# A change to a kernel

A Trainium2 kernel in Tile. Each change is traced through the code before it is run; then its result is given, and at the end why.

## The inputs

From the reference program:

~~~python
D_MODEL = 1024
BATCH = 1
SEQ = 1024
DEPTH = 1
CHUNK = 64
SUB = 16
N_SUB = CHUNK // SUB
EPS = 1e-6
A_HEADS = 8
A_DK = 128
A_KEY = A_HEADS * A_DK
A_DV = D_MODEL // A_HEADS
B_HEADS = 4
B_KEY = D_MODEL // 2
B_DK = B_KEY // B_HEADS
B_DV = D_MODEL // B_HEADS
B_RANK = 16
B_GATE_NORM = 16.0
C_HEADS = 8
C_DK = 128
C_KEY = C_HEADS * C_DK
C_DV = D_MODEL // C_HEADS
C_CONV = 4
C_QKV = 2 * C_KEY + D_MODEL
D_FF = 4 * D_MODEL
N_BRANCH = 3
SPLITS = (A_KEY, A_KEY, D_MODEL, D_MODEL,
          B_KEY, B_KEY, D_MODEL, B_RANK, D_MODEL,
          C_QKV, C_HEADS, C_HEADS, D_MODEL,
          N_BRANCH * D_MODEL)
N_IN = 2 * A_KEY + 2 * D_MODEL + 2 * B_KEY + 2 * D_MODEL + B_RANK + C_QKV + 2 * C_HEADS + D_MODEL + N_BRANCH * D_MODEL
_first_inputs = first_inputs
_narrow_inputs = first_inputs
D_MIX = D_MODEL
HEAD_DIM = 64
A_WIDTH = 3 * D_MIX // 8
A_HEADS_2 = A_WIDTH // HEAD_DIM
A_BLOCK = 128
B_WIDTH = 3 * D_MIX // 8
B_HEADS_2 = B_WIDTH // HEAD_DIM
def setup_inputs(seed=0):
    out = dict(first_inputs(seed))
    for name, value in second_inputs(seed + 1).items():
        if name != "x":
            out[name + "_2"] = value
    return out
def setup_inputs(seed=0):
    import zlib
    import numpy as np
    out = dict(_drawn_inputs(seed))
    spreads = {}
    factors = {'norm_mix_g_2': 8.0,
     'a_v_norm_g_2': 8.0,
     'a_spatial_w_2': 2.679,
     'a_spatial_b_2': 8.0,
     'b_conv_b_2': 8.0,
     'b_rg_w_2': 8.0,
     'b_rg_b_2': 64.0,
     'b_ig_w_2': 7.202,
     'b_ig_b_2': 64.0,
     'b_lambda_2': 4.785,
     'c_a_re_2': 64.0,
     'c_a_im_2': 39.048,
     'c_log_dt_2': 6.667,
     'c_b_re_2': 58.112,
     'c_b_im_2': 59.992,
     'c_c_re_2': 57.696,
     'c_c_im_2': 60.248,
     'c_glu_w_2': 7.092,
     'c_glu_b_2': 8.0,
     'mix_out_norm_g_2': 8.0,
     'norm_ffn_g_2': 8.0,
     'router_group_w_2': 4.708,
     'router_group_b_2': 8.0,
     'router_expert_w_2': 5.799,
     'router_expert_b_2': 64.0,
     'expert_w_gate_2': 4.708,
     'expert_w_up_2': 4.353,
     'expert_w_down_2': 4.366,
     'final_norm_g_2': 8.364}
    for name, (base, spread) in spreads.items():
        noise = np.random.default_rng([zlib.crc32(name.encode()), seed]).standard_normal(out[name].shape)
        drawn = base * np.exp(spread * noise) if base else spread * noise
        out[name] = jnp.asarray(drawn.astype(out[name].dtype))
    for name, factor in factors.items():
        out[name] = (out[name] * factor).astype(out[name].dtype)
    return out
~~~

## The kernel

This version passes the check below. Parts that the changes do not touch are left out, as marked.

~~~python
import math
from contextlib import ExitStack
import concourse.bass as bass
import concourse.tile as tile
from concourse import mybir
from concourse._compat import with_exitstack
import concourse._compat as _compat
def _quiet(msg, *args, **kwargs):
    pass
_compat.warn_once_per_call_stack = _quiet
_compat.log.warn_once_per_call_stack = _quiet
F32 = mybir.dt.float32
F32R = mybir.dt.float32r
I32 = mybir.dt.int32
U32 = mybir.dt.uint32
AF = mybir.ActivationFunctionType
OP = mybir.AluOpType
AX = mybir.AxisListType
PSUM = bass.MemoryType.PSUM
DRAM = bass.MemoryType.DRAM
POOL = mybir.EngineType.Pool
PE = mybir.EngineType.PE
T = 1024
D = 1024
NT = 8
EPS = 1e-6
PASSES = ((0, 0), (0, 1), (1, 0))
ORDER = [4 * g + j for j in range(4) for g in range(4)]
def bcast_rows(ap, n, parts=128):
    return bass.AP(tensor=ap.tensor, offset=ap.offset, ap=[[0, parts], [1, n]])
class Kern:
    PRI, PRC = 4000, 8000
    AHEAD = 6
# ... lines 34 to 40 stand in the diff
        s.ctx, s.tc, s.nc, s.A, s.out, s.dbg = ctx, tc, tc.nc, A, out, dbg or {}
        s.clk = 0.0
        s.cst = ctx.enter_context(tc.tile_pool(name="cst", bufs=1))
        s.dr = ctx.enter_context(tc.tile_pool(name="dr", bufs=1, space=DRAM))
        s.pp = ctx.enter_context(tc.tile_pool(name="pp", bufs=1, space=PSUM))
    def emit(s, name, ap, view=None):
# ... lines 47 to 63 left out
        return s.pp.tile([128, 512], F32, name="pl", tag="pl", bufs=2)
# ... lines 65 to 68 left out
    def consts(s):
        nc, cst = s.nc, s.cst
        with s.pool("cw") as w:
            fi = w.tile([128, 128], I32, name="fi")
            nc.gpsimd.iota(fi, pattern=[[1, 128]], base=0, channel_multiplier=0)
            pi = w.tile([128, 128], I32, name="pi")
            nc.gpsimd.iota(pi, pattern=[[0, 128]], base=0, channel_multiplier=1)
            xo = w.tile([128, 128], I32, name="xo")
            nc.vector.tensor_tensor(xo, fi, pi, op=OP.bitwise_xor)
            xf = w.tile([128, 128], F32, name="xf")
            nc.vector.tensor_copy(xf, xo)
            df = w.tile([128, 128], I32, name="df")
            nc.gpsimd.iota(df, pattern=[[1, 128]], base=0, channel_multiplier=-1)
# ... lines 82 to 92 left out
            nc.scalar.copy(s.oner, one)
# ... lines 94 to 97 left out
            for h in (1, 2, 4, 8, 16):
# ... lines 99 to 101 left out
                nc.vector.scalar_tensor_tensor(m, xf, float(2 * h), a, op0=OP.is_lt, op1=OP.mult)
# ... lines 103 to 105 left out
    def rsqrt(s, out, in_, scale, eps, n):
        nc = s.nc
        nc.vector.tensor_scalar(out, in_, scale, eps, op0=OP.mult, op1=OP.add)
        nc.gpsimd.tensor_tensor(out, out, s.mhalf[:out.shape[0], :n], op=OP.pow)
    def split(s, dst, src, n):
        s.nc.scalar.copy(dst[:, 0], src)
        s.nc.vector.tensor_sub(dst[:, 1], src, dst[:, 0].bitcast(F32))
    def piece(s, parts, k, at=None):
# ... lines 114 to 119 left out
        if at is None:
            at = s.wp, "wh", 3
        if isinstance(at, tuple):
            wp, tag, bufs = at
            w = wp.tile([128, 2, 512], F32R, name="wh", tag=tag, bufs=bufs)
        else:
            w = at
        rv = raw.rearrange("p (k n) -> p k n", k=k)[:, :, :off]
        wv = w.rearrange("p a (k n) -> p a k n", k=k)[:, :, :, :off]
        with s.tc.high_priority(s.PRI):
            s.nc.scalar.copy(wv[:, 0], rv)
            s.nc.vector.tensor_sub(wv[:, 1], rv, wv[:, 0].bitcast(F32))
        return w.rearrange("p a (k n) -> p a k n", k=k)
    def wcols(s, ap, *ranges, at=(None,) * 4):
        v = ap.rearrange("(k p) n -> p k n", p=128)
        return [s.piece([v[:, 2 * kp:2 * kp + 2, a:a + n] for a, n in ranges], 2, at[kp])
                for kp in range(4)]
    def run(s, gen):
        for _ in gen:
            pass
    def g_dense_ch(s, hT, W, evac, ths=(0, 1), ns=(0, 1)):
        acc = {}
        for kp in range(4):
            for n in ns:
                for th in ths:
# ... lines 145 to 147 left out
                    for k in range(2):
                        for i, (a, b) in enumerate(PASSES):
# ... lines 150 to 157 left out
    def g_dense_tok(s, hT, W, evac, tps=range(4)):
        acc = {}
        for kp in range(4):
            for tp in tps:
# ... lines 162 to 164 left out
                for j in range(2):
                    t = 2 * tp + j
                    for k in range(2):
                        for i, (a, b) in enumerate(PASSES):
# ... lines 169 to 188 left out
    def drive(s, blocks, queues):
        cur, state = None, [None] * len(queues)
        while True:
            best, moved = None, False
            for n, q in enumerate(queues):
                if state[n] is None:
                    if not q:
                        continue
                    state[n] = [q.pop(0), s.clk, None]
                st = state[n]
                if st[2] is not None:
                    if not st[2]():
                        continue
                    st[1:] = [max(st[1], s.clk), None]
                if st[1] > s.clk:
                    best = st[1] if best is None else min(best, st[1])
                    continue
                w = next(st[0], False)
                if w is False:
# ... lines 208 to 212 left out
            if moved:
                continue
            if cur is None:
                for i, (ok, fn) in enumerate(blocks[:s.AHEAD]):
                    if ok is None or ok():
# ... lines 218 to 220 left out
            if cur is not None:
                if next(cur, False) is False:
                    cur = None
            elif best is not None:
# ... lines 225 to 228 left out
    def to_T(s, src, dst, t4):
        nc = s.nc
        for g in range(2):
            pt = s.psl()
            for k in range(4):
                nc.tensor.transpose(pt[:, k * 128:(k + 1) * 128],
                                    src[:, (4 * g + k) * 128:(4 * g + k + 1) * 128], s.ident)
            pv = pt.rearrange("p (k t) -> p k t", k=4)
            hi = dst[:, 0, 4 * g:4 * g + 4, t4 * 128:(t4 + 1) * 128]
            nc.scalar.copy(hi, pv)
            nc.vector.tensor_sub(dst[:, 1, 4 * g:4 * g + 4, t4 * 128:(t4 + 1) * 128], pv,
                                 hi.bitcast(F32))
    def phase0(s, hT):
        nc, A = s.nc, s.A
        g = s.wk.tile([128, D], F32, name="gain0", tag="Gc", bufs=1)
        nc.scalar.dma_start(g, bcast_rows(A["ln_mix_pre"], D))
        x = A["x"][0].rearrange("(t p) d -> t p d", p=128)
        def norm(t):
            xt = (s.wc, s.wk)[t % 2].tile([128, D], F32, name="xt", tag=("wc", "ia")[t % 2], bufs=3)
            nc.sync.dma_start(xt, x[t])
            h = s.wc.tile([128, D], F32, name="h0", tag="ic", bufs=4)
            r = s.wk.tile([128, 1], F32, name="r0", tag="css", bufs=3)
            nc.scalar.activation(h, xt, AF.Square, accum_out=r)
            s.rsqrt(r, r, 1.0 / D, EPS, 1)
# ... lines 253 to 255 left out
        for t in range(NT):
            nxt = norm(t + 1) if t < NT - 1 else None
# ... lines 258 to 283 left out
    def units(s, hT, w_in, yT_d):
# ... lines 285 to 289 left out
        on = s.on
# ... lines 291 to 295 left out
        def gate(key, tag, off_g, off_m, onorm):
# ... lines 297 to 306 left out
        def first():
            free["ic"] -= 2
            free["ia"] -= 3
            P = P0
            W1 = s.wcols(w_in, (O["c_q"], 128), (O["c_k"], 128),
                         at=(V0[:, 0], V0[:, 1], (s.wk, "wa", 2), (s.wk, "wa", 2)))
# ... lines 313 to 329 left out
        for j in range(4):
            for hh in range(2):
                h = 2 * j + hh
                P = dict(h=h, j=j, hh=hh) if h else P0
# ... lines 334 to 378 left out
    def params1(s):
        nc, A, cst = s.nc, s.A, s.c1
        wk = s.wk
        rows = s.wc.tile([108, 128], F32, name="prow", tag="oc", bufs=1)
# ... lines 383 to 407 left out
        s.on = {}
# ... lines 409 to 412 left out
    def small1(s, hT, w_in, QB):
# ... lines 414 to 450 left out
        nc.scalar.activation(u, u, AF.Exp, scale=-1.0)
# ... lines 452 to 476 left out
        s.rows = s.dr.tile([2, 64, 128], F32, name="rows")
# ... lines 478 to 487 left out
    def decay_b(s):
# ... lines 489 to 493 left out
        for h in range(4):
# ... lines 495 to 497 left out
            for th in range(2):
# ... lines 499 to 501 left out
                mn.append(wk.tile([128, 512], F32, name="gmn", tag="tmp2", bufs=2))
# ... lines 503 to 527 left out
    def finish(s, y, po, cs, dv, G, gc, rho, osc, first):
# ... lines 529 to 533 left out
        nc.vector.tensor_reduce(ss[:, :n], sq[:, :n * dv].rearrange("p (c d) -> p c d", c=n),
                                axis=AX.X, op=OP.add)
# ... lines 536 to 552 left out
        if not first:
            yv = y[:, cs[0]:cs[0] + n, gc:gc + dv]
            nc.gpsimd.tensor_add(yv, yv, tmp[:, :n * dv].rearrange("p (c d) -> p c d", c=n))
    def gla(s, qkf, key, j, vc, dv, gc, osc, first, flush):
# ... lines 557 to 643 left out
        V = s.V
        S = None
        n = 512 // dv
        last = key == ("B", 3)
# ... lines 648 to 678 left out
        V = wk.tile([128, 8, 256], F32, name="V", tag="V", bufs=1)
# ... lines 680 to 728 left out
                o = wk.tile([128, 512], F32, name="yo", tag="te", bufs=s.B_TE)
# ... lines 730 to 737 left out
        nc.scalar.activation(acc, R, AF.Copy, scale=s.cw[:, 3, ci:ci + 1])
# ... lines 739 to 758 left out
    def tok_ss(s, src, keep, ss):
        nc, wk = s.nc, s.wk
        for g in range(2):
# ... lines 762 to 768 left out
            nc.vector.tensor_reduce(ss[:, 4 * g:4 * g + 4], sq.rearrange("p (c d) -> p c d", c=4),
                                    axis=AX.X, op=OP.add)
            yield s.W_T + (0.5 if keep is not None else 0.0)
    def prep_c(s, P):
# ... lines 773 to 779 left out
        be = s.wc.tile([128, 8, 128], F32, name="be", tag="be", bufs=1)
        nc.scalar.dma_start(be.rearrange("p c i -> p (c i)"), bcast_rows(s.rows[1, h * 8], T))
        E = s.wc.tile([128, 8, 128], F32, name="E", tag="E", bufs=1)
# ... lines 783 to 823 left out
    def prep_v(s, P):
        nc, wk = s.nc, s.wk
        h, v = P["h"], P["v"]
        P["B"] = B = s.wc.tile([128, 8, 128], F32, name="Bv", tag="wc", bufs=3)
# ... lines 828 to 835 left out
    def base_inverse(s):
# ... lines 837 to 840 left out
        X = s.wc.tile([128, 8, 32], F32, name="Xt", bufs=1)
# ... lines 842 to 853 left out
    def inverse(s, P):
# ... lines 855 to 859 left out
        X = s.wc.tile([128, 8, 128], F32, name="X", tag="br", bufs=1)
# ... lines 861 to 978 left out
        xt = pool.tile([128, D], F32, name="xr", tag="xr", bufs=2)
# ... lines 980 to 991 left out
    def phase2(s, yT_d, x1_d):
        nc, tc, A = s.nc, s.tc, s.A
        w = A["w_out"][0].rearrange("(k p) n -> p k n", p=128)
        yv = yT_d.rearrange("(k p) t -> p k t", p=128)
# ... lines 996 to 1025 left out
    def phase3(s, hT, x1_d, x2_d):
# ... lines 1027 to 1030 left out
        with s.pool("p3", "right") as pl, s.pool("p3a") as pa:
# ... lines 1032 to 1059 left out
            def rows(fb, nh, at=None):
                return [s.piece([dv[:, 2 * fb + k:2 * fb + k + 1, nh * 512:(nh + 1) * 512]], 1, at)
                        for k in range(2)]
            with s.pool("p3w", "right") as pw:
                at = ((pw, "wu", 8),) * 4
                s.dense_halves(hT, [expand(0, at), expand(1, at)])
            acc = pa.tile([128, 8, D], F32, name="acc")
            for fb in range(16 - s.LATE):
                if fb > 1:
                    s.dense_ch(hT, *expand(fb))
                for nh in range(2):
                    P = rows(fb, nh)
# ... lines 1072 to 1079 left out
            with s.pool("p3b") as pb:
                gp = s.gain(pb, "ln_mlp_post")
                gn = s.gain(pb, "norm_mix_g_2")
                P = [[rows(fb, nh, (pb, "wd", 4 * s.LATE - 2) if nh == 0 or fb < 15 else None)
# ... lines 1084 to 1099 left out
    def s5_tables(s, pl):
        nc, A, cst = s.nc, s.A, s.cst
        V = nc.vector
        src = pl.tile([8, 3, 2, 64], F32, name="s5src")
# ... lines 1104 to 1114 left out
        are, aim, dt = k[:, 0], k[:, 1], k[:, 2]
# ... lines 1116 to 1119 left out
        V.tensor_scalar(t, th, 0.15915494309189535, None, op0=OP.mult)
        V.tensor_scalar(t, t, 12582912.0, None, op0=OP.add)
        V.tensor_scalar(t, t, 12582912.0, None, op0=OP.subtract)
# ... lines 1123 to 1126 left out
        nc.scalar.activation(sh, th, AF.Sin, scale=0.5)
        nc.scalar.activation(em, ex, AF.Tanh, scale=0.5)
        nc.scalar.activation(t, ex, AF.Exp)
        V.scalar_tensor_tensor(em, t, 1.0, em, op0=OP.add, op1=OP.mult)
        s.r8 = cst.tile([128, 8], F32, name="r8")
        nc.scalar.activation(s.r8, ex, AF.Exp, scale=8.0)
        V.tensor_mul(c1, sh, sh)
        V.tensor_scalar(c1, c1, -2.0, None, op0=OP.mult)
        P = pl.tile([128, 2, 9, 8], F32, name="s5P")
        re1, im1 = k[:, 14], k[:, 15]
        V.scalar_tensor_tensor(re1, c1, 1.0, em, op0=OP.add, op1=OP.mult)
        V.tensor_add(re1, re1, c1)
        V.scalar_tensor_tensor(im1, em, 1.0, sn, op0=OP.add, op1=OP.mult)
# ... lines 1140 to 1161 left out
        B = pl.tile([128, 4, 8, 16], F32, name="s5B")
# ... lines 1163 to 1206 left out
        for g4 in range(4):
            ps = s.psl()
            for gi in range(4):
                g = g4 * 4 + gi
                gg, q = divmod(g, 8)
# ... lines 1212 to 1248 left out
    def phase4(s, hT, x2_d, x3_d, hn_d, next_pools):
        nc, tc, A = s.nc, s.tc, s.A
        pl = s.p4
# ... lines 1252 to 1257 left out
        def load_cols(name, n, k=1):
            t = pl.tile([128, k, n], F32, name=name.replace("_2", "p"))
            for i in range(k):
                src = A[name][0] if k == 1 else A[name][0][i]
                nc.scalar.dma_start(t[:, i], src.rearrange("(m p) -> p m", p=128))
            return t
        first = [e9("w9", F32R).rearrange("p a b c -> p (a b c)")[:, :2048]
                 .rearrange("p (n a c) -> p n a c", n=2, a=2) for _ in range(3)]
        first = [(f[:, 0], f[:, 1]) for f in first]
# ... lines 1267 to 1344 left out
        for e in range(2):
            src = A["a_spatial_b_2"][0]
# ... lines 1347 to 1411 left out
    def s5_front(s, pl, t4, e, cx):
        nc = s.nc
        V = nc.vector
# ... lines 1415 to 1420 left out
        X = e("s5X").rearrange("p a q n -> p (a q n)")[:, :2048].rearrange("p (g n) -> p g n", g=16)
        src = cxp_d.rearrange("g (q c) s n -> s c (g q) n", c=16)
# ... lines 1423 to 1452 left out
        V.tensor_tensor_scan(U[0], Rf, a, 0.0, op0=OP.mult, op1=OP.add)
        V.tensor_tensor_scan(U[1], Rf, b, 0.0, op0=OP.mult, op1=OP.add)
# ... lines 1455 to 1465 left out
        def back(dcol, glb):
# ... lines 1467 to 1473 left out
            y_d = s.dr.tile([8, 16, 16, 128], F32, name="s5y_d")
            for g4 in range(4):
                ps = s.psl()
                for gi in range(4):
                    g = g4 * 4 + gi
                    gg, q = divmod(g, 8)
                    o = ps[:, gi * 128:(gi + 1) * 128]
                    x = slice(gg * 64, gg * 64 + 64)
# ... lines 1482 to 1486 left out
                yo = pl.tile([128, 4, 128], F32, name="s5yo", tag="q2", bufs=3)
                nc.scalar.copy(yo, ps.rearrange("p (g n) -> p g n", g=4))
                nc.scalar.dma_start(y_d.rearrange("s c g n -> (s c) g n")[:, g4 * 4:g4 * 4 + 4], yo)
# ... lines 1490 to 1492 left out
            for g in range(2):
                yc = t4("s5yc")
                ycv = yc.rearrange("p (s n) -> p s n", s=8)
                for q in range(8):
                    nc.scalar.dma_start(ycv[q * 16:(q + 1) * 16],
                                        y_d.rearrange("s c g n -> g c s n")[g * 8 + q])
# ... lines 1499 to 1502 left out
                yg.append(yc)
            out = []
            for n in range(2):
                y = t4("s5out")
                yv = y.rearrange("p (n s) -> p s n", s=8)
                for th in range(2):
# ... lines 1509 to 1514 left out
                    nc.scalar.activation(tt, ps, AF.Tanh, scale=0.5, bias=glb[:, 0, n:n + 1])
                    V.scalar_tensor_tensor(yv[:, th * 4:(th + 1) * 4],
# ... lines 1517 to 1519 left out
                out.append(y)
            return out
        yield back
    def project(s, t4, e9, yA, yB, yC, x2_d, x3_d, hn_d, next_pools):
        nc, tc, A, pl = s.nc, s.tc, s.A, s.p4
        V = nc.vector
# ... lines 1526 to 1541 left out
        V.tensor_reduce(fold, s.ident.rearrange("p (j c) -> p c j", j=4)[:, :20], axis=AX.X, op=OP.add)
        lg = s.mo.tile([128, 8, 20], F32, name="lg")
        rn = pl.tile([128, 8], F32, name="rn")
        yT = [s.htile("y2T") for _ in range(2)]
        xv = x2_d.rearrange("(t p) d -> t p d", p=128)
        o1 = []
        def normed(Y, k0, scale, mul):
            acc = t4("ysq")
            for i, y in enumerate(Y):
# ... lines 1551 to 1558 left out
            r = pl.tile([128, 8], F32, name="yr", bufs=3)
            s.rsqrt(r, ps[:, :8], scale, EPS, 8)
            if mul != 1.0:
                V.tensor_scalar(r, r, mul, None, op0=OP.mult)
            for k, y in enumerate(Y, k0):
                for th in range(2):
                    x = slice(th * 512, (th + 1) * 512)
                    hi = yT[th][:, 0, k]
                    nc.scalar.activation(hi, y[:, x], AF.Copy, scale=g[:, k:k + 1])
# ... lines 1568 to 1572 left out
        def add(o, ps, r, t):
            with tc.high_priority(s.PRI):
                V.scalar_tensor_tensor(o, ps, r[:, t:t + 1], o, op0=OP.mult, op1=OP.add)
        def partial(ks, r):
            for cb in range(4):
                x = slice(cb * 256, (cb + 1) * 256)
                acc = [s.psd() for _ in range(4)]
                for kk in (ks[:2], ks[2:]):
                    if not kk:
                        continue
                    W = s.piece([w[:, kk[0]:kk[-1] + 1, x]], len(kk))
                    for t in range(8):
                        o = acc[t // 2][:, t % 2 * 256:(t % 2 + 1) * 256]
                        for n, k in enumerate(kk):
                            for i, (a, b) in enumerate(PASSES):
# ... lines 1588 to 1594 left out
        for t in range(8):
            o1.append(t4("o1"))
# ... lines 1597 to 1600 left out
        PA = [e9("pA", F32R).rearrange("p a b c -> p (a b c)")[:, :2048]
              .rearrange("p (n a c) -> p n a c", n=2, a=2) for _ in range(3)]
# ... lines 1603 to 1608 left out
        nc.scalar.dma_start(gn, bcast_rows(A["norm_ffn_g_2"], D))
        s.route_consts()
        H = {}
        def norm(t):
            with tc.high_priority(s.PRI):
                x = o1[t]
                nc.sync.dma_start(x3_d.rearrange("(t p) d -> t p d", p=128)[t], x)
# ... lines 1616 to 1618 left out
                s.rsqrt(rn[:, t:t + 1], ss, 1.0 / D, EPS, 1)
                V.scalar_tensor_tensor(h, x, rn[:, t:t + 1], gn, op0=OP.mult, op1=OP.mult)
                nc.sync.dma_start(hn_d.rearrange("(t p) d -> t p d", p=128)[t], h)
        def turn(t):
            with tc.high_priority(s.PRI):
                x, hT = o1[t], t4("hnT").rearrange("p (k t) -> p k t", k=8)
                for gg in range(2):
                    pt = s.psl()
                    for k in range(4):
                        nc.tensor.transpose(pt[:, k * 128:(k + 1) * 128],
                                            x[:, (4 * gg + k) * 128:(4 * gg + k + 1) * 128], s.ident)
                    nc.scalar.copy(hT[:, 4 * gg:4 * gg + 4], pt.rearrange("p (k t) -> p k t", k=4))
            H[t] = hT
        L = {}
        def logits(t):
            with tc.high_priority(s.PRI):
# ... lines 1635 to 1640 left out
                nc.scalar.copy(L[t], ps[:, :128])
# ... lines 1642 to 1647 left out
        def tl(name, *shape, dt=F32):
            n = math.prod(shape)
            if off[1] is None or off[0] + n > 1024:
# ... lines 1651 to 1655 left out
            if len(shape) > 1:
                k = dict(zip("abc", shape))
# ... lines 1658 to 1660 left out
        with tc.manual_schedule(engines={PE}):
            for t in range(10):
                if t < 8:
                    x = o1[t]
                    for nh in range(2):
                        ps = s.psd()
                        for k in range(3):
                            for i, (a, b) in enumerate(PASSES):
# ... lines 1669 to 1673 left out
                    if t >= 2:
                        logits_sum(t - 2)
                        if t - 2 in (s.ROUTE - 1, s.ROUTE + 1):
                            next(early)
# ... lines 1678 to 1686 left out
    def route_consts(s):
        nc, mo = s.nc, s.mo
        def iota(name, n, pattern, base, mul):
            t = mo.tile([128, n], F32, name=name)
            nc.gpsimd.iota(t, pattern=pattern, base=base, channel_multiplier=mul,
                           allow_small_or_imprecise_dtypes=True)
            return t
        s.iof = iota("iof", 128, [[1, 128]], 0, 0)
        s.tokf = iota("tokf", 16, [[1024, 2], [128, 8]], 1, 1).rearrange("p (i t) -> p i t", i=2)
        s.taken = mo.tile([128, 16], F32, name="taken")
# ... lines 1697 to 1702 stand in the diff
        n = hi - lo
        io = s.iof[:, None, :16]
        i4 = io[:, :, :4].to_broadcast([128, n, 4])
        scr = tl("rscr", n, 4)
        sc1 = tl("rsc1", n)
        def first_max(x, mx, oh):
            V.tensor_reduce(mx, x, axis=AX.X, op=OP.max)
            V.tensor_tensor(scr, x, mx[:, :, None].to_broadcast([128, n, 4]), op=OP.is_lt)
            V.scalar_tensor_tensor(scr, scr, 8.0, i4, op0=OP.mult, op1=OP.add)
            V.tensor_reduce(sc1, scr, axis=AX.X, op=OP.min)
# ... lines 1713 to 1720 left out
        V.tensor_reduce(gw, ge, axis=AX.X, op=OP.add)
# ... lines 1722 to 1727 left out
        V.tensor_reduce(es, pr.rearrange("p t (g e) -> p t e g", g=4), axis=AX.X, op=OP.add)
# ... lines 1729 to 1732 left out
        OH = [tl("OH", n, 16) for _ in range(2)]
        for oh, o in zip(OH, (o1, o2)):
# ... lines 1735 to 1748 left out
        if hi == 8:
            nc.tensor.matmul(ps[:, 128:144], s.ones, C[:, n], start=True, stop=True,
                             skip_group_check=True)
            s.cnt = s.mo.tile([128, 16], I32, name="cnt")
            V.tensor_copy(s.cnt, ps[:, 128:144])
            s.form = s.mo.tile([128, 16], I32, name="form")
# ... lines 1755 to 1763 left out
        dq = tl("dq", 2, n, dt=I32)
        df = tl("destf", 2, n)
        for i in range(2):
            V.tensor_mul(pr, OH[i], rk)
            V.tensor_reduce(df[:, i], pr, axis=AX.X, op=OP.add)
        V.tensor_copy(dq, df)
        di = tl("di", 2, 2 * n, dt=I32)
        dv = di.rearrange("p a (i t) -> p a i t", i=2)
        V.tensor_scalar(dv[:, 0], dq, 127, None, op0=OP.bitwise_and)
# ... lines 1773 to 1790 left out
        if hi == 8:
            s.slots = s.mo.tile([128, 128], I32, name="slots")
            V.tensor_scalar(s.slots, tb, -1.0, None, op0=OP.add)
        p = tl("rp", n)
        V.tensor_sub(p, m2, m1)
        nc.scalar.activation(p, p, AF.Exp)
        V.tensor_scalar(m1, p, 1.0, None, op0=OP.add)
        V.reciprocal(m1, m1)
        V.tensor_mul(s.gate[:, 0, lo:hi], m1, gw)
        V.tensor_mul(s.gate[:, 1, lo:hi], s.gate[:, 0, lo:hi], p)
        V.tensor_reduce(p, M.rearrange("p t (g e) -> p t e g", g=4)[:, :, 3], axis=AX.X, op=OP.add)
# ... lines 1802 to 1813 stand in the diff
        for kind, q, *i in list(s.at)[len(P):n]:
            late = len(P) % sum(s.B_RW) >= s.B_RW[0]
            i = i[0] if i else 0
            k = 4 if kind == "w" and i < 4 else 2
# ... lines 1818 to 1826 stand in the diff
                      for w in ("expert_w_gate_2", "expert_w_up_2")]
            elif kind == "w":
                vs = [rows("expert_w_down_2", ORDER[q])[:, 2 * i - 8:2 * i - 6]]
            n1 = t.shape[-1] // max(len(vs), 1)
            for j, v in enumerate(vs):
                if after is not None:
                    s.nc.vector.tensor_copy(t[:, 0, j * n1:j * n1 + 1], after[:, 0:1])
                s.nc.sync.dma_start(t[..., j * n1:(j + 1) * n1], v)
            P.append(t)
    def part(s, *k):
        return s.parts[s.at[k]]
    def weight(s, q, i):
        if i < 16:
            return s.part("w", q, i // 4)[:, i % 4]
        k, nh = divmod(i - 16, 2)
        return s.part("w", q, 4 + k // 2)[:, k % 2, nh * 512:(nh + 1) * 512]
    def moe(s, hn_d, x3_d, y_d):
# ... lines 1844 to 1857 stand in the diff
                nc.scalar.activation(junk, x, AF.Square, accum_out=rs)
                s.rsqrt(rs, rs, 1.0 / D, EPS, 1)
            def put(x, idx):
                d = nc.gpsimd.indirect_dma_start(
                    out=s.out, out_offset=bass.IndirectOffsetOnAxis(ap=idx, axis=0), in_=x,
                    in_offset=None, bounds_check=T - 1, oob_is_err=False)
# ... lines 1864 to 1879 stand in the diff
                    out=x, out_offset=None, in_=hn_d, in_offset=bass.IndirectOffsetOnAxis(
                        ap=(ifull if full else ia)[:n, o:o + 1], axis=0),
                    **({} if full else dict(bounds_check=T - 1, oob_is_err=False)))
            def gather(e, b, tag, bufs):
                x = pl.tile([128, D], F32, name="xg", tag=tag, bufs=bufs)
                fetch(e, b, x, True)
                return x
            def turn(x, xT):
                for g in range(2):
# ... lines 1889 to 1894 left out
                    nc.scalar.copy(hi, pv)
                    V.tensor_sub(xT[:, 1, 4 * g:4 * g + 4], pv, hi.bitcast(F32))
            def turn_half(x, xT, p):
                pt = s.psl()
                for k in range(8):
                    nc.tensor.transpose(pt[:, k * 64:(k + 1) * 64], x[p:p + 64, k * 128:(k + 1) * 128],
                                        s.ident[p:p + 64, p:p + 64])
                pv = pt.rearrange("p (k t) -> p k t", k=8)
                nc.scalar.copy(xT[:, :, :64], pv)
                V.tensor_sub(xT[:, :, 64:], pv, xT[:, :, :64].bitcast(F32))
            def cut(q, i):
# ... lines 1906 to 1945 stand in the diff
                        h = pl.tile([128, 10, 64], F32R, name="ehH", tag="ehH", bufs=1)
                        nc.scalar.copy(h[:, 4::5], s.ident.rearrange("p (a t) -> p a t", a=2))
                    else:
                        h = pl.tile([128, 2, 4, 128], F32R, name="ehT", tag="ehT", bufs=2)
                    B.append((xT, b, half, h, []))
                def bank(half, w):
                    return s.psd() if alone or not half else (s.pss, s.pst)[w]()
                def piece(i):
                    return ring[i % s.B_PC]
                def done(i):
# ... lines 1956 to 1958 left out
                    elif nxt is not None:
                        cut(nxt, n - 24)
                    for f in steps.get(i, ()):
                        f()
                def gate_up(blk, fh, k):
                    xT, _, half, _, P = blk
                    w = piece(8 * fh + k)
                    if len(P) == fh:
                        P.append(bank(half, fh))
                    if half:
# ... lines 1969 to 1971 left out
                    else:
                        for i, (a, c) in enumerate(PASSES):
                            nc.tensor.matmul(P[fh], xT[:, a, k], w[:, c], start=(k == 0 and i == 0),
                                             stop=(k == 7 and i == 2))
                def unit(blk, fh):
                    _, _, half, hT, P = blk
                    with tc.high_priority(s.PRI):
                        g, u = P[fh][:, :256], P[fh][:, 256:]
                        if half:
                            t = pl.tile([128, 512], F32, name="th", tag="yoh", bufs=1)
                            nc.scalar.copy(t[:, :256], g)
                            V.tensor_copy(t[:, 256:], u)
                        else:
                            t = pl.tile([128, 256], F32, name="et", tag="et", bufs=3)
                            nc.scalar.activation(t, g, AF.Tanh, scale=0.5)
                            V.scalar_tensor_tensor(t, t, 1.0, g, op0=OP.add, op1=OP.mult)
                            V.scalar_tensor_tensor(t, t, 0.5, u, op0=OP.mult, op1=OP.mult)
                    def turned():
# ... lines 1990 to 1994 left out
                        if half:
# ... lines 1996 to 2000 left out
                            nc.scalar.activation(y, g, AF.Tanh, scale=0.5)
# ... lines 2002 to 2004 left out
                        hi, lo = [hT[:, 5 * fh + i:5 * fh + i + 3:2] if half else hT[:, i, 2 * fh:2 * fh + 2]
                                  for i in range(2)]
                        nc.scalar.copy(hi, pv)
# ... lines 2008 to 2012 left out
                for blk in B:
                    for k in range(s.LEAD):
                        gate_up(blk, 0, k)
                        if blk is B[-1]:
                            done(k)
                turns = []
                for i in range(s.LEAD, 16):
                    if i == 8:
                        turns = [unit(blk, 0) for blk in B[::-1]]
                    for blk in B:
# ... lines 2023 to 2026 left out
                turns = [unit(blk, 1) for blk in B[::-1]]
                tail()
                Q = [[] for _ in B]
                def down(j, k, nh):
                    _, _, half, hT, _ = B[j]
                    if len(Q[j]) == nh:
                        Q[j].append(bank(half, nh))
                    w = piece(16 + 2 * k + nh)
                    for i, (a, c) in enumerate(PASSES):
                        r = 2 * k + k // 2 + a
                        h = hT[:, r:r + 2].rearrange("p a t -> p (a t)") if half else hT[:, a, k]
                        nc.tensor.matmul(Q[j][nh], h, w[:, c], start=(k == 0 and i == 0),
                                         stop=(k == 3 and i == 2))
                for n, (k, nh) in enumerate(((0, 0), (1, 0), (0, 1), (1, 1), (2, 0), (2, 1), (3, 0), (3, 1))):
                    for j in range(len(B)):
                        down(j, k, nh)
# ... lines 2043 to 2072 stand in the diff
            X = [X[0] + [pl.tile([128, D], F32, name=f"xg1{i}"), xg2] for i in range(2)]
            def fetch_all(q):
                e, xs = ORDER[q], X[q % 2]
                form[q] = nc.values_load(s.form[0:1, e:e + 1], min_val=0, max_val=4)
                c = cnt[q] = nc.values_load(s.cnt[0:1, e:e + 1], min_val=0, max_val=1024)
                fetch(e, 0, xs[0], q < 2)
                for i in tc.Switch({POOL: form[q]}, 5) if q >= 2 else (0,):
# ... lines 2080 to 2088 left out
                turn(X[q % 2][0], XT)
            nop = lambda: None
            with tc.manual_schedule(engines={POOL, PE}):
                fetch_all(0)
                s.load(sum(s.B_RW), X[0][0])
                ready(0)
# ... lines 2095 to 2101 stand in the diff
                        fetch_all(q + 1)
                    c = cnt[q]
                    e = ORDER[q]
                    b0 = (XT, 0, False, nop)
                    b1 = (XT1, 1, False, lambda: turn(X[q % 2][1], XT1))
                    def later(b, last):
                        xs = [gather(e, b + i, "yo2", 2) for i in range(2)]
                        body(q, [(XT, b, False, lambda: turn(xs[0], XT)),
                                 (XT1, b + 1, False, lambda: turn(xs[1], XT1))],
                             nxt if last else q, tail if last else nop)
# ... lines 2112 to 2118 left out
                    def run(*specs):
                        return lambda: body(q, specs, nxt, tail)
                    def half(xT, i):
                        return xT, i, True, lambda: turn_half(X[q % 2][i], xT, 64 * (q % 2) if i == 2 else 0)
                    forms = (many, run(b0, b1, half(XT2, 2)), run(b0, b1), run(b0, half(XTH, 1)), run(b0))
                    for i in tc.Switch(form[q], 5):
                        forms[i]()
# ... lines 2126 to 2135 stand in the diff
            s.wp = ds.enter_context(s.pool("wp"))
            s.hp = ds.enter_context(s.pool("hp"))
            yT_d = s.phase1()
            s.second(ds, yT_d, x1_d, x2_d, x3_d, hn_d, y_d)
    def second(s, ds, yT_d, x1_d, x2_d, x3_d, hn_d, y_d):
        with ExitStack() as es:
            s.mo = es.enter_context(s.pool("mo", "right"))
# ... lines 2143 to 2153 stand in the diff
                s.load(s.EARLY)
            with s.pool("p4e", "right") as s.p4e, s.pool("p4", "right") as s.p4:
                s.phase4(hT, x2_d, x3_d, hn_d, next_pools)
            s.rw.append(es.enter_context(s.pool("rwb")))
            s.moe(hn_d, x3_d, y_d)
_INS = [
# ... lines 2160 to 2168 left out
def kernel(**inputs):
# ... lines 2170 to 2174 left out
    for name in _INS:
        a = _np.ascontiguousarray(inputs[name])
        arrays[f"in_{name}_dram"] = a
        args[name] = nc.dram_tensor(f"in_{name}_dram", a.shape, mybir.dt.from_np(a.dtype),
                                    kind="ExternalInput").ap()
    out = nc.dram_tensor("out_0_dram", (1, T, D), F32, kind="ExternalOutput").ap()
# ... lines 2181 to 2185 left out
~~~

## The check

Each version is built for the chip and then run in the instruction-level simulator with its race detector on. The run must end, and the outputs must be finite and agree with the reference within bounds. A version can fail by a data race, a semaphore race, a deadlock, NaN or inf, wrong values, a read of memory that it has not written, or a refusal by the build. The simulator fills memory that was never written with NaN and refuses most reads of bytes that still belong to an earlier tile. Tile gives a tile its slot at its first write; tiles of one tag take their slots in the order in which the code first writes them, while other ready work may be reordered; a deadlock over slots is found when the kernel is built.

## Change 1, to the kernel above

~~~diff
--- before.py
+++ after.py
@@ -34,7 +34,7 @@
     W_Q0, W_LV, W_S, W_FI, W_T, W_H, W_BI = 2.79, 2.35, 1.0, 4.5, 1.69, 1.6, 40.0
     W_FL, W_PC, W_R, W_FB, W_F0, W_D = 15.6, 16.93, 1.0, 21.76, 20.0, 5.0
     B_RAW, B_TE, LATE, B_RW, ROUTE, EARLY = 2, 2, 2, (10, 4), 4, 6
-    F_G, F_A, F_T = 5, 15, ((2, 8, 14), (10, 16, 22))
+    F_G, F_T, TILES = 5, (4, 7, 11), (0, 1, 2, 1)
     T_A, T_B, LEAD = 10, 2, 4
     POOLCUT, B_PC = (10, 13, 19, 22), 6
     def __init__(s, ctx, tc, A, out, dbg):
@@ -1697,6 +1697,9 @@
         nc.vector.memset(s.taken, 0.0)
         s.gate = mo.tile([128, 2, 8], F32, name="gate")
         s.rest = mo.tile([128, 8], I32, name="rest")
+        s.dump = mo.tile([128, 128], I32, name="dump")
+        nc.gpsimd.iota(s.dump.rearrange("p (e b) -> p e b", b=8), pattern=[[0, 16], [128, 8]], base=1,
+                       channel_multiplier=1)
     def route(s, lg, lo, hi, tl):
         nc, tc = s.nc, s.tc
         V = nc.vector
@@ -1802,12 +1805,8 @@
         V.scalar_tensor_tensor(p, p, 1024.0, s.tokf[:, 0, lo:hi], op0=OP.mult, op1=OP.add)
         V.tensor_scalar(s.rest[:, lo:hi], p, -1.0, None, op0=OP.add)
         if hi == 8:
-            gg = s.mo.tile([128, 2, 8, 2], F32, name="gg")
-            for i in range(2):
-                V.tensor_copy(gg[:, i, :, 0], s.gate[:, i])
-                V.tensor_copy(gg[:, i, :, 1], s.gate[:, 1 - i])
-            nc.sync.dma_start(s.gate_d.rearrange("(i t p) c -> p (i t) c", p=128, i=2),
-                              gg.rearrange("p i t c -> p (i t) c"))
+            nc.sync.dma_start(s.gate_d.rearrange("(i t p) c -> p (i t c)", p=128, i=2),
+                              s.gate.rearrange("p i t -> p (i t)"))
     def load(s, n, after=None):
         A, P = s.A, s.parts
         rows = lambda name, e: A[name][0][e].rearrange("(k p) n -> p k n", p=128)
@@ -1818,9 +1817,7 @@
             t = s.rw[late].tile([128, k, 2048 // k], F32, name="part", tag="rw", bufs=s.B_RW[late])
             vs = []
             if kind == "x":
-                vs = [s.x3v[:, 2 * q - 24:2 * q - 22]]
-            elif kind == "y":
-                vs = [s.yv[:, q::8]]
+                vs = [s.x3v[:, 2 * q:2 * q + 2]]
             elif kind == "w" and i < 4:
                 f, r = divmod(i, 2)
                 vs = [rows(w, ORDER[q])[:, 4 * r:4 * r + 4, f * 256:(f + 1) * 256]
@@ -1844,14 +1841,14 @@
         nc, tc, A = s.nc, s.tc, s.A
         V = nc.vector
         with s.pool("me") as pl:
-            ia, ir = pl.tile([128, 128], I32, name="ia"), s.slots
+            ia, ir = [pl.tile([128, 128], I32, name=n) for n in ("ia", "ir")]
             ifull = pl.tile([128, 128], I32, name="ifull")
-            last = s.slots.rearrange("p (g e b) -> p g e b", g=4, e=4)[:, :, 3]
-            own, oth = [pl.tile([128, 4, 8], I32, name=n) for n in ("own", "oth")]
-            V.tensor_single_scalar(own, last, 2 * T - 1, op=OP.bitwise_and)
-            V.tensor_single_scalar(oth, own, T, op=OP.bitwise_xor)
-            for v, m in ((ifull, T - 1), (ia, 3 * T - 1), (ir, 4 * T - 1)):
+            own = pl.tile([128, 128], I32, name="own")
+            for v, m in ((ifull, T - 1), (ia, 3 * T - 1), (own, 2 * T - 1)):
                 V.tensor_single_scalar(v, s.slots, m, op=OP.bitwise_and)
+            V.tensor_single_scalar(ir, s.slots, 0, op=OP.is_lt)
+            V.tensor_tensor(ir, ir, s.dump, op=OP.mult)
+            V.tensor_tensor(ir, ir, ifull, op=OP.add)
             gf = pl.tile([128, D], F32, name="gf")
             nc.scalar.dma_start(gf, bcast_rows(A["final_norm_g_2"], D))
             def ss_rms(rs, x, junk):
@@ -1864,16 +1861,13 @@
                 tc.add_to_no_dep_group("out", d.ins)
                 tc.declare_no_dep(d.ins, group="out", reason="rows of the output are disjoint")
             def rest(t):
-                x, y = s.part("x", 12 + t // 2)[:, t % 2], s.part("y", t)
-                rs = []
-                def add():
-                    for i in range(2):
-                        V.scalar_tensor_tensor(x, y[:, i], s.gate[:, i, t:t + 1], x, op0=OP.mult, op1=OP.add)
-                def scale():
-                    rs.append(pl.tile([128, 1], F32, name="rs", tag="rs", bufs=4))
-                    ss_rms(rs[0], x, y[:, 0])
-                    V.scalar_tensor_tensor(x, x, rs[0], gf, op0=OP.mult, op1=OP.mult)
-                return add, scale, lambda: put(x, s.rest[:, t:t + 1])
+                x = s.part("x", t // 2)[:, t % 2]
+                rs = pl.tile([128, 1], F32, name="rs", tag="rs", bufs=4)
+                def sums():
+                    junk = pl.tile([128, D], F32, name="junk", tag="yo2", bufs=2)
+                    ss_rms(rs, x, junk)
+                return (sums, lambda: V.scalar_tensor_tensor(x, x, rs, gf, op0=OP.mult, op1=OP.mult),
+                        lambda: put(x, s.rest[:, t:t + 1]))
             def fetch(e, b, x, full=False):
                 n, o = x.shape[0], 8 * e + b
                 nc.gpsimd.indirect_dma_start(
@@ -1906,40 +1900,29 @@
                 x, w = s.weight(q, i), ring[i % s.B_PC]
                 nc.scalar.copy(w[:, 0], x)
                 (nc.gpsimd if i in s.POOLCUT else V).tensor_sub(w[:, 1], x, w[:, 0].bitcast(F32))
-            def others(q, specs):
-                E, adds = [], []
+            def get(q, specs):
                 for j, (_, b, half, _) in enumerate(specs):
-                    if j == 2:
-                        for add in adds:
-                            add()
-                        adds = []
                     m = 64 if half else 128
-                    o, c = ORDER[q] * 8 + b, ORDER[q] // 4
-                    y = pl.tile([m, D], F32, name="yr", tag="yo2", bufs=2)
-                    g = pl.tile([128, 2], F32, name="gr", tag="gr", bufs=3)
-                    x = s.part("f", q)[:m, j] if j < 2 else pl.tile([m, D], F32, name="xr", tag="yo2", bufs=2)
-                    for d, src, i in ((x, x3_d, ifull[:m, o:o + 1]), (g[:m], s.gate_d, own[:m, c, b:b + 1]),
-                                      (y, y_d, oth[:m, c, b:b + 1])):
+                    o, x = ORDER[q] * 8 + b, None
+                    g = pl.tile([m, 1], F32, name="gr", tag="gr", bufs=3)
+                    loads = [(g, s.gate_d, own)]
+                    if q >= 12:
+                        x = s.part("f", q)[:m, j] if j < 2 else pl.tile([m, D], F32, name="xr", tag="yoh", bufs=1)
+                        loads.append((x, x3_d, ifull))
+                    for d, src, i in loads:
                         nc.gpsimd.indirect_dma_start(
                             out=d, out_offset=None, in_=src,
-                            in_offset=bass.IndirectOffsetOnAxis(ap=i, axis=0))
-                    E.append((x, g))
-                    adds.append(lambda x=x, y=y, g=g, m=m: V.scalar_tensor_tensor(
-                        x, y, g[:m, 1:2], x, op0=OP.mult, op1=OP.add))
-                return E, adds
+                            in_offset=bass.IndirectOffsetOnAxis(ap=i[:m, o:o + 1], axis=0))
+                    yield x, g
             def body(q, specs, nxt, tail):
                 alone = len(specs) == 1
                 B, E, steps = [], [], {}
-                if q >= 12:
-                    def get():
-                        e, adds = others(q, specs)
-                        E.extend(e)
-                        steps.setdefault(s.F_A, []).extend(adds)
-                    steps = {s.F_G: [get]}
-                    if nxt != q:
-                        for j, at in enumerate(s.F_T):
-                            for f, n in zip(rest(2 * q - 24 + j), at):
-                                steps.setdefault(n, []).append(f)
+                steps = {s.F_G: [lambda: E.extend(get(q, specs))]}
+                if q >= 12 and nxt != q:
+                    n = sum(s.TILES[:q - 12])
+                    for t in range(2 * n, 2 * n + 2 * s.TILES[q - 12]):
+                        for f, at in zip(rest(t), s.F_T):
+                            steps.setdefault(at + 3 * (t - 2 * n), []).append(f)
                 for xT, b, half, prep in specs:
                     prep()
                     if half:
@@ -2043,30 +2026,26 @@
                     done(16 + 2 * k + nh)
                     if n >= (s.T_B if alone else 1) and turns:
                         turns.pop(0)()
-                if E:
-                    for (_, b, half, _, _), p, (x, g) in zip(B, Q, E):
-                        m = 64 if half else 128
-                        for j in range(2):
-                            xh = x[:, j * 512:(j + 1) * 512]
-                            V.scalar_tensor_tensor(xh, p[j][:m], g[:m, 0:1], xh, op0=OP.mult, op1=OP.add)
-                        rs = pl.tile([128, 1], F32, name="rs", tag="rs", bufs=4)[:m]
-                        junk = pl.tile([m, D], F32, name="junk", tag="yo2", bufs=2)
-                        ss_rms(rs, x, junk)
-                        V.scalar_tensor_tensor(x, x, rs, gf[:m], op0=OP.mult, op1=OP.mult)
-                        o = ORDER[q] * 8 + b
-                        put(x, ia[:m, o:o + 1])
-                    return
-                for (_, b, half, _, _), p in zip(B, Q):
+                for (_, b, half, _, _), p, (x, g) in zip(B, Q, E):
                     m = 64 if half else 128
-                    yo = pl.tile([m, D], F32, name="yo", tag="yoh" if half else "yo2", bufs=1 if half else 2)
-                    nc.scalar.copy(yo[:, :512], p[0][:m])
-                    V.tensor_copy(yo[:, 512:], p[1][:m])
                     o = ORDER[q] * 8 + b
-                    d = nc.gpsimd.indirect_dma_start(
-                        out=y_d, out_offset=bass.IndirectOffsetOnAxis(ap=ir[:m, o:o + 1], axis=0),
-                        in_=yo, in_offset=None, bounds_check=2 * T - 1, oob_is_err=False)
-                    tc.add_to_no_dep_group("y", d.ins)
-                    tc.declare_no_dep(d.ins, group="y", reason="rows of y_d are disjoint")
+                    if x is None:
+                        yo = pl.tile([m, D], F32, name="yo", tag="yoh" if half else "yo2", bufs=1 if half else 2)
+                        nc.scalar.activation(yo[:, :512], p[0][:m], AF.Copy, scale=g)
+                        V.tensor_scalar(yo[:, 512:], p[1][:m], g, None, op0=OP.mult)
+                        d = nc.gpsimd.indirect_dma_start(
+                            out=y_d, out_offset=bass.IndirectOffsetOnAxis(ap=ir[:m, o:o + 1], axis=0),
+                            in_=yo, in_offset=None, compute_op=OP.add)
+                        tc.add_to_no_dep_group(f"y{q}", d.ins)
+                        tc.declare_no_dep(d.ins, group=f"y{q}", reason="rows of an expert are disjoint")
+                        continue
+                    for j in range(2):
+                        xh = x[:, j * 512:(j + 1) * 512]
+                        V.scalar_tensor_tensor(xh, p[j][:m], g, xh, op0=OP.mult, op1=OP.add)
+                    rs = pl.tile([m, 1], F32, name="rs", tag="rs", bufs=4)
+                    ss_rms(rs, x, pl.tile([m, D], F32, name="junk", tag="yo2", bufs=2))
+                    V.scalar_tensor_tensor(x, x, rs, gf[:m], op0=OP.mult, op1=OP.mult)
+                    put(x, ia[:m, o:o + 1])
             cnt, form = {}, {}
             X = [[pl.tile([128, D], F32, name="xg0")] for _ in range(1)] * 2
             xg2 = pl.tile([128, D], F32, name="xg2")
@@ -2095,7 +2074,7 @@
                 for i in range(s.B_PC):
                     cut(0, i)
                 for q in range(16):
-                    s.load(s.at["w", q, 0] + sum(s.B_RW))
+                    s.load(s.first[q] + sum(s.B_RW))
                     nxt = None if q == 15 else q + 1
                     tail = nop if q == 15 else (lambda: ready(q + 1))
                     if q < 15:
@@ -2126,10 +2105,10 @@
     def main(s):
         nc, tc = s.nc, s.tc
         dt = lambda n, *sh: s.dr.tile(list(sh), F32, name=n)
-        x3_d, hn_d = (dt(n, T, D) for n in ("x3_d", "hn_d"))
+        x1_d, hn_d = (dt(n, T, D) for n in ("x1_d", "hn_d"))
         y_d = dt("y_d", 2 * T, D)
-        x1_d, x2_d = y_d[:T], y_d[T:]
-        s.gate_d = dt("gate_d", 2 * T, 2)
+        x3_d, x2_d = y_d[:T], y_d[T:]
+        s.gate_d = dt("gate_d", 2 * T, 1)
         with ExitStack() as ds:
             s.c1 = ds.enter_context(s.pool("c1"))
             s.consts()
@@ -2143,11 +2122,13 @@
             hT = s.phase2(yT_d, x1_d)
             hT = s.phase3(hT, x1_d, x2_d)
             s.parts, s.rw, s.at = [], [], {}
+            s.first, tiles = [], iter(range(4))
             for q in range(16):
-                for k in [("w", q, i) for i in range(6)] + ([] if q < 12 else [
-                        ("f", q), ("x", q), ("y", 2 * q - 24), ("y", 2 * q - 23)]):
+                s.first.append(len(s.at))
+                for k in ([("x", next(tiles)) for _ in range(s.TILES[q - 12])] if q >= 12 else []) + [
+                        ("w", q, i) for i in range(6)] + ([("f", q)] if q >= 12 else []):
                     s.at[k] = len(s.at)
-            s.x3v, s.yv = (v.rearrange("(n p) d -> p n d", p=128) for v in (x3_d, y_d))
+            s.x3v = x3_d.rearrange("(n p) d -> p n d", p=128)
             def next_pools():
                 ds.close()
                 s.rw.append(es.enter_context(s.pool("rwa")))
~~~

### Trace

1. The hunks, in order.
   - Constants: `F_A` goes; `F_G` stays 5; `F_T` becomes `(4, 7, 11)`; `TILES = (0, 1, 2, 1)` is new.
   - `route_consts`: new tile `s.dump` [128,128] I32, filled by a GpSimd iota.
   - `route`: `gg` goes; `s.gate` is sent straight to a one-column `gate_d`.
   - `load`: kind "y" goes; "x" loads `x3v[:, 2q:2q+2]`.
   - `moe` head: `ia`, `ir`, `ifull` and `own` become separate [128,128] tiles; `oth` goes.
   - `rest`: `junk` takes tag `yo2`; there is no add of y.
   - `get` replaces `others`: `gr` is [m,1], and the third `xr` moves from tag `yo2` (bufs 2) to `yoh` (bufs 1).
   - `body` tail: experts q < 12 scale by the gate and scatter with `compute_op=OP.add` into `y_d`.
   - Main loop: `s.load(s.first[q] + sum(s.B_RW))`.
   - `main`: `x3_d = y_d[:T]`, `x2_d = y_d[T:]`, `x1_d` separate, `gate_d` is [2T,1].
   - `second`: `s.at` gets "x" entries before the weights of q >= 12, and `s.first` is recorded.

2. Are the scatter indices legal? `tokf` is 1024·i + 128·t + p + 1 and `s.slots` is a sum minus 1, so a filled slot holds 1024·i + token and an empty one, if its sum is zero, holds -1. For a filled slot `is_lt` gives 0, so `ir` is `slots & 1023`, the token's row. For an empty one `ir` is 1023 + dump, with dump = 1 + 128·b + p. At b=0, p=0 that is 1024; at b=7, p=127 it is 2047. Every index is within `y_d`'s 2T rows, so the missing bounds check costs nothing there. The 2T products and sums are far below 2^24, where the Trainium skill's VectorE page calls fp32 arithmetic on integers exact.

3. Do rows repeat inside one DMA? Filled slots of one expert name distinct tokens and empty ones name distinct dump rows by p. The Trainium skill's DMA page says a repeated destination in an accumulate loses addends; no index repeats here. It also says another accumulate in flight on the same bytes loses a write. Blocks b of one expert have disjoint rows, dump rows included, and the group name `f"y{q}"` removes only dependencies within one q. Different q overlap in rows, but their groups differ, so Tile's ordering through `y_d` remains.

4. Is every accumulated byte written first? `x3_d` is written by `norm(t)` for t = 0..7 (`nc.sync.dma_start(x3_d...[t], x)`). The dump half is `x2_d`, an earlier phase's result that phase 4 has read before the experts begin. The accumulate is issued from GpSimd, which is where the DMA page puts accumulate.

5. The gate. `own` is `slots & 2047`, so a filled slot reads row 1024·i + token, and the store places `gate[p, i, t]` at i·1024 + t·128 + p. These match. An empty slot reads row 2047, which exists. The store's element-strided side resembles the one in `load_cols`. Whether `(i t c)` merges with c=1 is builder behaviour that the printed lines do not settle.

6. Slots of tag `yoh`, bufs 1. In the printed lines its users in pool `pl` are `th` in `unit` when `half`, `yo` when `half`, and now `xr` in `get` for j >= 2 when q >= 12. The three-spec form is `run(b0, b1, half(XT2, 2))`: its third spec has b=2, half True, m=64. Can `xr` and `th` be alive together?

7. Follow that form at q = 12.
   - `steps = {s.F_G: [lambda: E.extend(get(q, specs))]}` puts `get` at step 5. `done(i)` runs `for f in steps.get(i, ())`.
   - The lead loop calls `done` for 0..3. The call for 4..15 stands in left-out lines 2023-2026, but step 5 belongs to that loop since the down loop calls `done(16 + ...)`.
   - At step 5, `get` reaches j=2, makes `xr` with `tag="yoh", bufs=1`, and the indirect gather of `x3_d` is its first write. `xr` takes the only `yoh` slot.
   - At i = 8, `turns = [unit(blk, 0) for blk in B[::-1]]` begins with the half block. `unit` makes `th` with the same tag and bufs, and `nc.scalar.copy(t[:, :256], g)` is its first write. It needs `xr` released.

8. When is `xr` released? Its last accessors are in the tail: `V.scalar_tensor_tensor(xh, p[j][:m], g, xh, ...)`, then the norm, then `put(x, ia[...])`. `p` is `Q[2]`, the half block's down-projection banks. Those matmuls read `hT`, which the `turned()` closures fill from `th`. So `th` waits for `xr`'s last read, `xr`'s last read waits for the down matmuls, and these wait for `th`. That is a cycle. `unit(blk, 1)` needs the slot a second time, so moving `get` a few steps later within the gate/up loop would still meet it. Tags are served in code order and no spare slot exists. Before the change `xr` stood in `yo2` and did not meet `th`.

9. Does the path have to be taken at run time? All branches of `tc.Switch(form[q], 5)` are traced for q = 12..15, so the cycle stands in the program whatever the counts, and a slot cycle is found at build.

10. The other tags briefly. `gr` bufs 3 serves at most three specs. `rest`'s `junk` in `yo2` is used and freed within `sums`. `rs` bufs 4 serves one body's tiles and the rest tiles in turn; no cycle shows up there.

11. Loading of the rest tiles. At q=12 the entries are w at 72..77 and f at 78; `TILES[0]` is 0. Then `first[13]` = 79 and ("x", 0) is index 79. At q=11, `first[11]` is 66 and `s.load(66 + 14)` loads indices up to 79. So rows 0..255 of `x3_d` are read in program order ahead of q=11's scatter (ORDER[11] = 4·3+2 = 14), and Tile makes the scatter wait behind that read. Tokens there that use expert 14 and are finished by `rest` lose that term. This is a second fault, of values, ordered and so not a race. In the old list index 79 was an x tile that nothing accumulated into, and the first y stood at 80, loaded at q=12.

12. Weighing. The cycle on `yoh` is met at build, on every schedule; the early load of x tile 0 would give wrong values only if the kernel ran. The forecast is a deadlock over slots found while the kernel is built, with wrong values as the next candidate.

Verdict before the run: it deadlocks (chance of passing: 3 in 100).

### Result

The version deadlocked.

~~~text
DeadlockException: Deadlock detected!
Tile th_60852 (needed by I-60853, InstTensorCopy from kernel.py::1965) is waiting for a slot of tag 'yoh' of pool 'me' (bufs=1); all of that tag's slots are held by xr_60825.
If the tiles on a line above must be live at the same time, raise bufs= for their tag or give some of them another tag.
  line 2162, in kernel: with tile.TileContext(nc, schedule_with_timeline_sim=True) as tc:
~~~

## Trying a fix

Steps 6 to 8 found this: `th_60852` waits for tag 'yoh' of pool 'me', bufs=1, whose slot `xr_60825` keeps until the tail. `yo2` has a second slot for the passing `junk`. The patch also mends step 11's early load by listing "x" entries after "w" and "f".

~~~diff
--- before.py
+++ after.py
@@ -1908,5 +1908,5 @@
                     loads = [(g, s.gate_d, own)]
                     if q >= 12:
-                        x = s.part("f", q)[:m, j] if j < 2 else pl.tile([m, D], F32, name="xr", tag="yoh", bufs=1)
+                        x = s.part("f", q)[:m, j] if j < 2 else pl.tile([m, D], F32, name="xr", tag="yo2", bufs=2)
                         loads.append((x, x3_d, ifull))
                     for d, src, i in loads:
@@ -2126,6 +2126,6 @@
             for q in range(16):
                 s.first.append(len(s.at))
-                for k in ([("x", next(tiles)) for _ in range(s.TILES[q - 12])] if q >= 12 else []) + [
-                        ("w", q, i) for i in range(6)] + ([("f", q)] if q >= 12 else []):
+                for k in [("w", q, i) for i in range(6)] + ([] if q < 12 else [
+                        ("f", q)] + [("x", next(tiles)) for _ in range(s.TILES[q - 12])]):
                     s.at[k] = len(s.at)
             s.x3v = x3_d.rearrange("(n p) d -> p n d", p=128)
~~~

`xr` holds one `yo2` slot while each `junk` passes through the other, so `th` finds `yoh` free. Entry ("x", 0) moves from 79 to 86; q=12 loads only to 85 and q=13 loads to 92, after the scatter of q=11. Each body still has its parts inside the window of 14. No tag grows. The remaining risk is a race or value fault around the accumulating scatters that the deadlock hid. Chance of passing: 74 in 100.

The patched version passed the check.

The run confirms the two hunks together, in the simulator and not on a chip. Neither was tested alone, so it does not prove that the early load gave wrong values. The patch cures the deadlock and keeps the accumulating scatter. It gives up one of two `yo2` slots from step 5 to the tail in the three-block form, and the early load of x tile 0. Raising `yoh` to `bufs=2` is another place, if space allows.

## Why change 1 failed

The deciding rule comes from the code and the message: one slot cannot serve two tiles that must be live together, here with the holder's release depending on the waiter. Before the change `xr` stood in `yo2`, which left the `yoh` slot free for `th`.

The load order has its own rule, by recount and not by a run: a read that stands before an accumulate in program order misses its terms. The old list protected this by placing the first y at 80.

On a chip. The build stops while the instructions are being ordered, so no program exists and nothing reaches a chip.

The trace in hindsight. The forecast was right, by the right cause. Steps 6 to 8 decided it, and the message confirms the holder and the waiter.

Step 7 rested on the left-out call of `done` for 4 to 15, and step 8 on the left-out body of `turned`; the result settles both as far as the cycle needs.

Step 11's second fault recounts correctly, but its wrong values were not run. The patched version does not have it. Step 5's doubt about merging `(i t c)` is settled for the build, since the patched version keeps that store and passes.

To carry over. When a change moves a tile to another pool tag, list every tile of that tag in each form of the body. Count those that are live at the same time against `bufs`: beside the moved tile's slot, one must be free for each tile that is first written while the moved tile is held, if the moved tile's last use depends on it; tiles that are live one after another can pass through the same slot. Check the same with the moved tile as the one that waits. Such a tile does no harm where a slot is free for it, as the `junk` in `yo2` shows.
